# A change to a kernel

A Trainium2 kernel in Tile. Each change is traced through the code before it is run; then its result is given, and at the end why.

## The inputs

From the reference program:

~~~python
D_MODEL = 1024
BATCH = 1
SEQ = 256
DEPTH = 2
D_FF = 2816
DSA_HEADS = 4
DSA_HEAD_DIM = 128
IDX_HEADS = 8
IDX_DIM = 64
TOPK_MAX = 256
RWKV_HEADS = 8
RWKV_HEAD_DIM = 64
RWKV_WIDTH = RWKV_HEADS * RWKV_HEAD_DIM
DECAY_LORA = 64
AAA_LORA = 64
GATE_LORA = 128
RWKV_GN_EPS = 64e-5
DIFF_HEADS = 4
DIFF_QK_DIM = 64
DIFF_V_DIM = 2 * DIFF_QK_DIM
N_BRANCH = 3
BRANCH_WIDTH = 512
Q_BLOCK = 128
NORM_EPS = 1e-6
A_QKV = DSA_HEADS * DSA_HEAD_DIM
A_IQ = IDX_HEADS * IDX_DIM
DSA_SEGMENTS = (A_QKV, A_QKV, A_QKV, A_IQ, IDX_DIM, IDX_HEADS)
RWKV_SEGMENTS = (RWKV_WIDTH, RWKV_WIDTH, RWKV_WIDTH, DECAY_LORA, AAA_LORA, GATE_LORA)
DIFF_SEGMENTS = (DIFF_HEADS * 2 * DIFF_QK_DIM, DIFF_HEADS * 2 * DIFF_QK_DIM, DIFF_HEADS * DIFF_V_DIM)
GATE_COLS = N_BRANCH * D_MODEL
GROUP_SEGMENTS = (sum(DSA_SEGMENTS), sum(RWKV_SEGMENTS), sum(DIFF_SEGMENTS), GATE_COLS)
D_IN = sum(GROUP_SEGMENTS)
RWKV_STREAM = sum(RWKV_SEGMENTS)
kernel_name = 'hybrid_dsa_rwkv7_diffattn_block'
~~~

The reference program's inputs, by name, type and shape:

~~~text
x: float32 [1, 256, 1024]
ffn1_norm_pre: float32 [2, 1024]
ffn1_norm_post: float32 [2, 1024]
ffn1_w_gate: float32 [2, 1024, 2816]
ffn1_w_up: float32 [2, 1024, 2816]
ffn1_w_down: float32 [2, 2816, 1024]
mix_norm_pre: float32 [2, 1024]
mix_norm_post: float32 [2, 1024]
w_in: float32 [2, 1024, 8520]
rwkv_mu: float32 [2, 1792]
rwkv_w0: float32 [2, 512]
rwkv_w_up: float32 [2, 64, 512]
rwkv_a0: float32 [2, 512]
rwkv_a_up: float32 [2, 64, 512]
rwkv_g_up: float32 [2, 128, 512]
rwkv_k_k: float32 [2, 512]
rwkv_k_a: float32 [2, 512]
rwkv_r_k: float32 [2, 512]
rwkv_ln_w: float32 [2, 512]
rwkv_ln_b: float32 [2, 512]
diff_lambda_q1: float32 [2, 64]
diff_lambda_k1: float32 [2, 64]
diff_lambda_q2: float32 [2, 64]
diff_lambda_k2: float32 [2, 64]
diff_subln: float32 [2, 128]
w_branch: float32 [2, 3, 512, 1024]
w_out: float32 [2, 1024, 1024]
ffn2_norm_pre: float32 [2, 1024]
ffn2_norm_post: float32 [2, 1024]
ffn2_w_gate: float32 [2, 1024, 2816]
ffn2_w_up: float32 [2, 1024, 2816]
ffn2_w_down: float32 [2, 2816, 1024]
~~~

## The kernel

This version passes the check below. Parts that the changes do not touch are left out, as marked.

~~~python
import math
from contextlib import ExitStack, contextmanager
import numpy as np
import concourse.bass as bass
from concourse import mybir
F32 = mybir.dt.float32
F32R = mybir.dt.float32r
I32 = mybir.dt.int32
AF = mybir.ActivationFunctionType
OP = mybir.AluOpType
AX = mybir.AxisListType
D = 1024
T = 256
DEPTH = 2
FF = 2816
EPS = 1e-6
RING = 4
EXTRA = 7
WARM = 13, 6
LAG = 2
PLACE = {"ffn1": 8, "mix": 48, "ffn2": 8}
GN_EPS = 64e-5
CDEC = math.exp(-0.5)
C_Q, C_K, C_V, C_QI, C_KI = 0, 512, 1024, 1536, 2048
C_RW = 2120
C_DQ, C_DK, C_DV = 3912, 4424, 4936
C_G = 5448
NEG = -1.0e30
LOW = -3.0e38
USED = -3.4e38
class Block:
    def __init__(self, tc, ins, out, ctx):
        self.tc, self.nc, self.ins, self.out = tc, tc.nc, ins, out
        self.cst = self.pool(ctx, "cst")
        self.xp = self.pool(ctx, "xp")
        self.x = [None, None]
        self.hp = self.pool(ctx, "hp")
        self.rawp = self.pool(ctx, "rawp", 2)
        self.pool(ctx, "line").tile([128, 16], F32, name="line")
        self.ring = self.pool(ctx, "ring", RING)
# ... lines 41 to 45 left out
        self.pool(ctx, "line2").tile([128, 8], F32, name="line")
        self.dr = self.pool(ctx, "dr", 2, space=bass.MemoryType.DRAM)
        self.acc = self.pool(ctx, "acc", 3, space=bass.MemoryType.PSUM)
# ... lines 49 to 56 left out
    def pool(self, ctx, name, bufs=1, **kw):
        if "space" not in kw:
            kw["reuse_waits"] = "tile"
        return ctx.enter_context(self.tc.tile_pool(name=name, bufs=bufs, **kw))
    def pn(self):
        return self.tc.high_priority(offset=6000000)
    def p0(self):
        return self.tc.high_priority(offset=4000000)
    def pe(self):
        return self.tc.high_priority(offset=3000000)
    def p1(self):
        return self.tc.high_priority(offset=2000000)
    @contextmanager
    def behind(self, *ins):
        with ExitStack() as c:
            for i in ins:
                if i is not None:
                    c.enter_context(self.tc.issue_after(i.ins))
            yield
    def bank(self, pool, name="ps"):
        return pool.tile([128, 512], F32, name=name, tag="b")
    def wide(self):
        self.turn += 1
        return self.bank((self.acc, self.rwp)[self.turn % 2])
    def constants(self):
        nc, c = self.nc, self.cst
        def t(shape, name, dt=F32):
            return c.tile(shape, dt, name=name)
        jz = self.gbp.tile([128, D], F32, name="jf", tag="gb")
# ... lines 86 to 90 left out
        def cmp(name, op):
            m = t([128, 128], name)
            nc.vector.tensor_scalar(m, jf, 0.0, None, op0=op)
            return m
# ... lines 95 to 105 left out
        def blk(d, m):
            nc.gpsimd.memset(m, 1.0)
            v = m.rearrange("p (b c) -> p b c", c=d)
            nb = 128 // d
            nc.gpsimd.affine_select(out=v, in_=v, compare_op=OP.is_ge, fill=0.0, base=0,
                                    pattern=[[-d, nb], [0, d]], channel_multiplier=1)
            nc.gpsimd.affine_select(out=v, in_=v, compare_op=OP.is_ge, fill=0.0, base=d - 1,
                                    pattern=[[d, nb], [0, d]], channel_multiplier=-1)
            return m
# ... lines 115 to 127 left out
        def causal(name, keep, fill):
            m = t([128, 256], name)
            nc.gpsimd.memset(m, keep)
            nc.gpsimd.affine_select(out=m[:, 128:256], in_=m[:, 128:256], compare_op=OP.is_ge, fill=fill, base=0,
                                    pattern=[[-1, 128]], channel_multiplier=1)
            return m
        self.cmS = causal("cmS", 0.0, LOW)
        t([128, 8], "line")
    def keep_warm(self, n):
        with self.pn(), self.behind(self.tr):
            ps = self.bank(self.acc)
            for _ in range(n):
                self.nc.tensor.matmul(ps, self.zero[:, :128], self.zero, start=True, stop=True)
    def tick(self):
        for job in list(self.jobs):
            with self.p1(), self.behind(self.last, self.small):
                if next(job, job) is job:
                    self.jobs.remove(job)
    def drain(self, *jobs):
        while any(j in self.jobs for j in jobs):
            self.tick()
    def start(self, job):
        self.jobs.append(job)
        return job
    def mm(self, *a, **k):
        self.small = self.nc.tensor.matmul(*a, **k)
    def tpose(self, *a, **k):
        self.small = self.nc.tensor.transpose(*a, **k)
    def load(self, src, k, n):
        raw = self.rawp.tile([128, 2048], F32, name="raw", tag="raw")
        r = raw[:, :k * n].rearrange("p (k n) -> p k n", n=n)
        with self.p0():
            cut = k if self.dma is not None else k // 2
            for a, b in ((0, cut), (cut, k)):
                if a < b:
                    self.dma = self.nc.sync.dma_start(r[:, a:b], src[a * 128:b * 128].rearrange("(k p) n -> p k n", p=128))
        if self.after_load is not None:
            f, self.after_load = self.after_load, None
            with self.behind(self.dma):
                f()
        return r
    def split(self, src, k, n, pool=None):
        pool = pool or self.ring
        hi = pool.tile([128, 1024], F32R, name="wh", tag="wh")[:, :k * n].rearrange("p (k n) -> p k n", n=n)
        lo = pool.tile([128, 1024], F32R, name="wl", tag="wl")[:, :k * n].rearrange("p (k n) -> p k n", n=n)
        with self.p0(), self.behind(*(self.first if self.last is None else ())):
            pair = self.split_to(hi, lo, src)
        if self.last is None:
            self.first = pair
        return hi, lo
    def split_to(self, hi, lo, src):
        return self.nc.scalar.copy(hi, src), self.nc.vector.tensor_sub(lo, src, hi.bitcast(F32))
    def mm3(self, ps, xh, xl, wh, wl, first, last, weights_stationary):
        mm = self.nc.tensor.matmul
        if weights_stationary:
            mm(ps, wh, xl, start=first, stop=False)
            mm(ps, wh, xh, start=False, stop=False)
            self.last = mm(ps, wl, xh, start=False, stop=last)
        else:
            mm(ps, xl, wh, start=first, stop=False)
            mm(ps, xh, wh, start=False, stop=False)
            self.last = mm(ps, xh, wl, start=False, stop=last)
    def run_skew(self, steps, head=0, tail=0):
        n = len(steps)
        order = [(t, i, None) for t in range(2) for i in range(head)]
        order += [(t, i, None) for i in range(head, n - tail) for t in range(2)]
        order += [(t, i, b) for t in range(2) for b in range(2) for i in range(n - tail, n)]
        held = {}
        for j, (t, i, b) in enumerate(order):
            if self.later and (head and j == head - 1 or tail and j == len(order) - 2):
                self.later.pop(0)()
            if i not in held:
                wait = RING <= i < head or i >= n - tail
                held[i] = steps[i][0](self.extra if wait else self.ring)
            steps[i][1](t, held[i], b)
            self.tick()
    def steps_b(self, rows, n, ksteps, xk, psum, done=None):
# ... lines 205 to 207 left out
        def mk(k0):
            def ld(pool):
                if k0 % (2 * per) == 0:
                    kk = min(2 * per, ksteps - k0)
                    raws[0] = self.load(rows(k0, kk), kk, n)
                o = k0 % (2 * per)
                return self.split(raws[0][:, o:o + per, :], per, n, pool)
            def go(t, w, only):
                if k0 == 0:
                    ps[t] = [psum() for _ in range(nb)]
                for kk in range(per):
                    xh, xl = xk(k0 + kk, t)
                    for b in range(nb) if only is None else (only,):
                        c0, c1 = b * 512, min(n, b * 512 + 512)
                        self.mm3(ps[t][b][:, :c1 - c0], xh, xl, w[0][:, kk, c0:c1], w[1][:, kk, c0:c1],
                                 k0 + kk == 0, k0 + kk == ksteps - 1, False)
                if k0 + per == ksteps and done is not None and only in (None, nb - 1):
                    done(t, ps[t])
            return ld, go
# ... lines 227 to 229 left out
    def load_a(self, w, c0, n):
        return self.load(w[:, c0:c0 + n], 8, n)
    def gemm_a(self, raw, n, ps):
        for j in range((n + 127) // 128):
            m = min(128, n - j * 128)
            wh, wl = self.split(raw[:, :, j * 128:j * 128 + m], 8, m)
            for k in range(8):
                self.mm3(ps[:m, j * 256:(j + 1) * 256], self.hh[:, k, :], self.hl[:, k, :],
                         wh[:, k, :], wl[:, k, :], k == 0, k == 7, True)
                if k % 8 == 7:
                    self.tick()
# ... lines 241 to 254 left out
    def bcast(self, row, n, pool, tag, name):
        g = pool.tile([128, n], F32, name=name, tag=tag)
        with self.p0(), self.behind(self.dma):
            self.nc.sync.dma_start(g, bass.AP(tensor=row.tensor, offset=row.offset, ap=[[0, 128], [1, n]]))
        return g
    def rstd(self, parts, width):
        nc = self.nc
        ss = self.st.tile([128, 2], F32, name="ss")
        s = 1.0 / math.sqrt(width)
        for i, p in enumerate(parts):
            j = self.sq.tile([128, 512], mybir.dt.bfloat16, name="junk")
            nc.scalar.activation(j, p, AF.Square, scale=s, accum_out=ss[:, i:i + 1])
        r = self.st.tile([128, 1], F32, name="rstd")
        nc.gpsimd.tensor_scalar(r, ss[:, 0:1], ss[:, 1:2], EPS, op0=OP.add, op1=OP.add)
        nc.gpsimd.tensor_tensor(r, r, self.mhalf[:, 0:1], op=OP.pow)
        return r
    def pre_norm(self, t):
        nc = self.nc
        if not self.phases:
            return
        if t == 0:
# ... lines 276 to 281 left out
        with self.pn():
            xs = [self.x[t][:, h * 512:(h + 1) * 512] for h in range(2)]
            r = self.rstd(xs, D)
            for h in range(2):
                xn = self.junk.tile([128, 512], F32, name="xn")
                nc.vector.scalar_tensor_tensor(xn, xs[h], r, g[:, h * 512:(h + 1) * 512], op0=OP.mult, op1=OP.mult)
                xns.append(xn)
        def rest():
            with self.pn(), self.behind(self.last):
                for h in range(2):
                    ps = self.bank(self.atp).rearrange("p (k c) -> p k c", c=128)
                    for k in range(4):
                        self.tr = nc.tensor.transpose(ps[:, k, :], xns[h][:, k * 128:(k + 1) * 128], self.ident)
                    sl = (slice(None), slice(h * 4, h * 4 + 4), slice(t * 128, t * 128 + 128))
                    pair = self.split_to(self.hh[sl], self.hl[sl], ps)
                if self.last is None:
                    self.first = pair
# ... lines 299 to 302 left out
    def new_h(self):
        o = PLACE[self.phases[0][0]]
        self.h = self.hp.tile([128, 16 * T + 40], F32R, name="h")[:, o - 8:o - 8 + 16 * T].rearrange(
            "p (k a c) -> p k a c", k=8, a=2)
        self.hl, self.hh = self.h[:, :, 0, :], self.h[:, :, 1, :]
    def hx(self, k, t):
        s = slice(t * 128, t * 128 + 128)
        return self.hh[:, k, s], self.hl[:, k, s]
    def post_norm(self, t, ps, g, factor):
        nc = self.nc
        with self.pn():
            r = self.rstd(ps, D)
            ys = []
            for h in range(2):
                y = self.junk.tile([128, 512], F32, name="xn")
                nc.vector.scalar_tensor_tensor(y, ps[h], factor, g[:, h * 512:h * 512 + 512], op0=OP.mult, op1=OP.mult)
                ys.append(y)
            for h, y in enumerate(ys):
                s = slice(h * 512, h * 512 + 512)
                nc.vector.scalar_tensor_tensor(self.x[t][:, s], y, r, self.x[t][:, s], op0=OP.mult, op1=OP.add)
                if not self.phases:
                    nc.sync.dma_start(self.out[0, t * 128:t * 128 + 128, s], self.x[t][:, s])
        self.pre_norm(t)
    def ffn(self, l, p, ctx):
# ... lines 327 to 331 left out
        gh = [gp.tile([128, 2, T], F32R, name=f"gh{i}") for i in range(11)]
        gl = [gp.tile([128, 2, T], F32R, name=f"gl{i}") for i in range(11)]
        gate = {}
        def gate_done(t, ps):
            gate[t] = ps[0]
        def up_done(t, ps):
            with self.p1():
                a = self.junk.tile([128, 512], F32, name="xn")
                nc.scalar.activation(a, gate[t], AF.Silu)
                nc.vector.tensor_mul(a, a, ps[0])
                tr = self.bank(self.atp).rearrange("p (k c) -> p k c", c=128)
                for k in range(4):
                    nc.tensor.transpose(tr[:, k, :], a[:, k * 128:(k + 1) * 128], self.ident)
                for q in range(2):
                    s = slice(t * 128, t * 128 + 128)
                    self.split_to(gh[q][:, :, s], gl[q][:, :, s], tr[:, 2 * q:2 * q + 2, :])
        def rows(w):
            return lambda k0, k: w[k0 * 128:(k0 + k) * 128, 0:512]
        acc = self.wide
        self.run_skew(self.steps_b(rows(wg), 512, 8, self.hx, acc, gate_done)
                      + self.steps_b(rows(wu), 512, 8, self.hx, acc, up_done), head=8 if self.last is not None else 4)
        for b in range(2, 11):
            rg = self.load_a(wg, b * 256, 256)
            ru = self.load_a(wu, b * 256, 256)
            a, u = self.junk.tile([128, 512], F32, name="xn"), up.tile([128, 512], F32, name="un")
# ... lines 357 to 364 left out
        def gx(k, t):
            s = slice(t * 128, t * 128 + 128)
            return gh[k // 2][:, k % 2, s], gl[k // 2][:, k % 2, s]
        self.run_skew(self.steps_b(lambda k0, k: wd[k0 * 128:(k0 + k) * 128, :], D, 22, gx, acc,
                                   lambda t, ps: self.post_norm(t, ps, gpost, 0.5)), tail=EXTRA)
    def params(self, l):
        nc, ins, prm = self.nc, self.ins, self.prm
        rows = self.ep.tile([128, 512], F32, name="prow", tag="s")[:34, :128]
        r = 0
        with self.p0(), self.behind(self.dma):
# ... lines 375 to 377 left out
            self.wau = prm.tile([128, 512], F32, name="wau")
            nc.sync.dma_start(self.wau[0:64, :], ins["rwkv_w_up"][l])
            nc.sync.dma_start(self.wau[64:128, :], ins["rwkv_a_up"][l])
            self.gup = prm.tile([128, 512], F32, name="gup")
# ... lines 382 to 386 left out
        lq = self.ep.tile([128, 512], F32, name="lq", tag="s")[:, :256].rearrange("p (a c) -> p a c", c=64)
# ... lines 388 to 391 left out
        with self.p1():
            ps = self.bank(self.atp)
            nc.tensor.transpose(ps[:, :34], rows, self.ident[:34, :34])
            col = prm.tile([128, 34], F32, name="col")
# ... lines 396 to 398 left out
            self.omu = prm.tile([128, 14], F32, name="omu")
            nc.vector.tensor_scalar(self.omu, self.mu, -1.0, 1.0, op0=OP.mult, op1=OP.add)
            self.oka = prm.tile([128, 4], F32, name="oka")
            nc.vector.tensor_scalar(self.oka, self.k_a, -1.0, 1.0, op0=OP.mult, op1=OP.add)
            self.rkb = prm.tile([128, 4, 2], F32, name="rkb")
            nc.vector.tensor_tensor(self.rkb, self.bones[:, None, :].to_broadcast([128, 4, 2]),
                                    self.r_k[:, :, None].to_broadcast([128, 4, 2]), op=OP.mult)
            pr = self.ep.tile([128, 512], F32, name="lpr", tag="s")[:, :128].rearrange("p (a c) -> p a c", c=64)
            lv = lq.rearrange("p (a b) c -> p a b c", b=2)
            nc.vector.tensor_tensor(pr, lv[:, :, 0, :], lv[:, :, 1, :], op=OP.mult)
            e = prm.tile([128, 2], F32, name="lam2")
            nc.vector.tensor_reduce(e, pr, axis=AX.X, op=OP.add)
            self.lam2 = e
    def mixer(self, l, ctx):
# ... lines 413 to 416 left out
        for t in range(2):
            d = self.dr.tile([128, D], F32, name=f"xd{t}")
            nc.sync.dma_start(d, self.x[t])
            xd.append(d)
        acc = lambda: self.bank(self.acc)
        va, vd = (self.xp.tile([128, 2, 512], F32, name=n, tag=tag) for n, tag in (("va", "x0"), ("vd", "x1")))
        def rows(c0):
            return lambda k0, k: w[k0 * 128:(k0 + k) * 128, c0:c0 + 512]
        def keep(dst):
            def f(t, ps):
                with self.pe():
                    nc.scalar.copy(dst[:, t, :], ps[0])
            return f
        wb = ins["w_branch"][l]
        gates, mx, kept = {}, {}, {}
        def gate(n, t, h):
            if n != 1 and (n, h) != (0, 0):
                return self.ep.tile([128, 512], F32, name="g", tag="s")
            key, o = (n, t if n == 1 else 0), h if n == 1 else t
            if not o:
                kept[key] = (self.tp.tile([128, 1024], F32, name="g1", tag="qk", bufs=4) if n == 1 else
                             self.xp.tile([128, 1024], F32, name="g0", tag="x0"))
            return kept[key][:, o * 512:o * 512 + 512]
        def gate_steps(n, h, acc=acc):
            def gate_done(t, ps):
                with self.pe():
                    gates[n, t, h] = gate(n, t, h)
                    nc.scalar.copy(gates[n, t, h], ps[0])
            return self.steps_b(rows(C_G + n * D + h * 512), 512, 8, self.hx, acc, gate_done)
        self.ep = self.pool(ctx, "ep", 10, side="right")
        with ExitStack() as c0:
            self.extra = self.pool(c0, "extra", 3)
            self.run_skew(self.steps_b(rows(C_V), 512, 8, self.hx, self.wide, keep(va))
                          + gate_steps(2, 0, self.wide), head=8)
        self.yp = self.pool(ctx, "yp")
        self.y2 = self.pool(ctx, "y2")
        c2 = ExitStack()
        c2.__enter__()
        self.tp = self.pool(c2, "tp", 2)
        c1 = ExitStack()
        c1.__enter__()
        self.rs = self.pool(c1, "rs", 2, side="right")
        self.lp = self.pool(c1, "lp", 12, side="right")
        self.arp = self.pool(c1, "arp", 4, side="right")
        self.params(l)
        def cols(c0, tag):
            d = self.tp.tile([128, 4, T], F32, name=tag, tag="qk", bufs=4)
            for b in range(2):
                raw = self.load_a(w, c0 + b * 256, 256)
                ps = acc()
                self.gemm_a(raw, 256, ps)
                with self.pe():
                    nc.scalar.copy(d[:, 2 * b:2 * b + 2, :], ps.rearrange("p (j c) -> p j c", c=T))
            return d
        self.gp = None
        st = {}
        st["qi"] = cols(C_QI, "qi")
        raw = self.load_a(w, C_KI, 72)
        ps = acc()
        self.gemm_a(raw, 72, ps)
        with self.pe():
            st["kw"] = self.tp.tile([128, 512], F32, name="kw", tag="rl", bufs=1)[:72, :T]
            nc.scalar.copy(st["kw"], ps[:72, :T])
        dsa = self.start(self.dsa(st, va))
        rwkv = self.rwkv_in(w, l, st)
        st["q"] = cols(C_Q, "q")
        st["k"] = cols(C_K, "k")
        self.run_skew(self.steps_b(rows(C_DV), 512, 8, self.hx, acc, keep(vd)))
        st["dq"] = cols(C_DQ, "dq")
        while "scored" not in st:
            self.tick()
        st["dk"] = cols(C_DK, "dk")
        diff = self.start(self.diff(st, vd))
        def pieces(y):
            return lambda k, t: tuple(p[k // 2][:, k % 2, t * 128:t * 128 + 128] for p in y)
        def proj_steps(n, y, prev=None, keep=False, last=False, acc=acc):
            def proj_done(h):
                def f(t, ps):
                    with self.p1():
                        g = gates[n, t, h]
                        nc.vector.tensor_mul(g, g, ps[0])
                        if prev is not None:
                            p = gates[prev, t, h]
                            nc.vector.tensor_add(p if keep else g, g, p)
                        if last:
                            tr = self.bank(self.atp).rearrange("p (k c) -> p k c", c=128)
                            for k in range(4):
                                nc.tensor.transpose(tr[:, k, :], g[:, k * 128:(k + 1) * 128], self.ident)
                            mx[t, h] = [self.ep.tile([128, 4, 128], F32R, name=n, tag="s") for n in ("mh", "ml")]
                            self.split_to(*mx[t, h], tr)
                return f
            out = []
            for h in range(2):
                src = lambda k0, k, h=h: wb[n, k0 * 128:(k0 + k) * 128, h * 512:h * 512 + 512]
                out += self.steps_b(src, 512, 4, pieces(y), acc, proj_done(h))
            return out
        def open_gates(*ns):
            for (n, _, _), g in gates.items():
                if n in ns:
                    nc.scalar.activation(g, g, AF.Sigmoid)
        for n, h in ((0, 0), (0, 1), (1, 0), (1, 1), (2, 1)):
            self.run_skew(gate_steps(n, h))
            if (n, h) == (1, 0):
                with self.p1():
                    open_gates(0)
        self.run_skew(proj_steps(0, st["ya"]))
        self.drain(rwkv)
        c1.__exit__(None, None, None)
        self.gp = self.pool(ctx, "gp", side="right")
        yb = self.new_y(self.gp)
        with self.p1():
            for i in range(2):
                self.split_to(yb[0][i], yb[1][i], st["yb"][:, 2 * i:2 * i + 2, :])
        with self.p1(), self.behind(self.exp):
            open_gates(1, 2)
        self.run_skew(proj_steps(1, yb, prev=0, keep=True))
        self.drain(dsa, diff)
        for t in range(2):
            self.x[t] = self.xp.tile([128, D], F32, name=f"xr{t}", tag=f"x{t}")
            nc.sync.dma_start(self.x[t], xd[t])
        gpost = self.bcast(ins["mix_norm_post"][l], D, self.gbp, "gb", "gpost")
        c2.__exit__(None, None, None)
        self.extra = self.pool(ctx, "extra", EXTRA)
        steps = proj_steps(2, st["yc"], prev=0, last=True, acc=self.wide)
        wo = ins["w_out"][l]
        steps += self.steps_b(lambda k0, k: wo[k0 * 128:(k0 + k) * 128, :], D, 8,
                              lambda k, t: tuple(p[:, k % 4, :] for p in mx[t, k // 4]), self.wide,
                              lambda t, ps: self.post_norm(t, ps, gpost, 1.0))
        self.run_skew(steps, tail=EXTRA)
    def new_y(self, pool):
        return [[pool.tile([128, 2, T], F32R, name=n, tag="y", bufs=8 if pool is self.gp else 4) for _ in range(2)]
                for n in ("yh", "yl")]
    def softmax(self, lm, n, S, name):
        nc = self.nc
        nm = self.st.tile([128, 4], F32, name="nm" + name)
        sm = self.st.tile([128, 4], F32, name="sm" + name)
        nc.vector.tensor_reduce(nm[:, :n], lm, axis=AX.X, op=OP.max, negate=True)
        for i in range(n):
            self.exp = nc.scalar.activation(lm[:, i, :], lm[:, i, :], AF.Exp, bias=nm[:, i:i + 1], accum_out=sm[:, i:i + 1])
        nc.vector.reciprocal(sm[:, :n], sm[:, :n])
        return sm
    def dsa(self, st, va):
        nc = self.nc
        qi, kw = st["qi"], st["kw"]
        ki = self.tp.tile([128, T], F32, name="ki", bufs=1)
        ps = self.bank(self.atp)
        self.mm(ps[:, :T], self.id2, kw[0:64, :], start=True, stop=True)
        nc.scalar.copy(ki, ps[:, :T])
        wi = self.tp.tile([128, 2, 8], F32, name="wi", bufs=1)
        ps = self.bank(self.atp)
        for t in range(2):
            self.tpose(ps[:, t * 8:t * 8 + 8], kw[64:72, t * 128:t * 128 + 128], self.ident[64:72, 64:72])
        nc.scalar.mul(wi, ps[:, :16].rearrange("p (t h) -> p t h", h=8), 8 ** -0.5)
        sel = []
        for t in range(2):
            S = 128 * (t + 1)
            o = 256 - S
            ts = slice(t * 128, t * 128 + 128)
            sc = self.tp.tile([128, S], F32, name="sc", tag="sc", bufs=2)
            for g in range(2):
                yield
                pss = [self.bank(self.atp)[:, :2 * S].rearrange("p (j s) -> p j s", s=S) for _ in range(2)]
                for j in range(2):
                    for b in range(2):
                        rw = slice(b * 64, b * 64 + 64)
                        self.mm(pss[b][:, j, :], qi[rw, 2 * g + j, ts], ki[rw, :S], start=True, stop=True)
                for b, ps in enumerate(pss):
                    rl = self.tp.tile([128, 512], F32, name="rl", tag="rl", bufs=1)[:, :2 * S].rearrange("p (j s) -> p j s", s=S)
                    nc.scalar.activation(rl, ps, AF.Relu, scale=0.125)
                    for j in range(2):
                        src = self.cmS[:, o:] if g == b == j == 0 else sc
                        head = 2 * (2 * g + j) + b
                        nc.vector.scalar_tensor_tensor(sc, rl[:, j, :], wi[:, t, head:head + 1], src,
                                                       op0=OP.mult, op1=OP.add)
            for _ in range(8):
                m8 = self.st.tile([128, 8], F32, name="m8")
                nc.vector.max(m8, sc)
                nc.vector.match_replace(sc, m8, sc, USED)
            nc.vector.tensor_scalar(sc, sc, USED, NEG, op0=OP.not_equal, op1=OP.mult)
            nc.vector.tensor_add(sc, sc, self.cmS[:, o:])
            sel.append(sc)
        st["scored"] = True
        while "k" not in st:
            yield
        q, k = st["q"], st["k"]
        pt0 = self.tp.tile([128, 4, T], F32, name="pt0", tag="pt0", bufs=1)
        pt1 = self.tp.tile([128, 4, 128], F32, name="pt1", tag="pt1", bufs=1)
        for t in range(2):
            S = 128 * (t + 1)
            ts = slice(t * 128, t * 128 + 128)
            lm = self.tp.tile([128, 1024], F32, name="lm", tag="lm", bufs=1)[:, :4 * S].rearrange("p (j s) -> p j s", s=S)
            for h2 in range(2):
                yield
                ps = self.bank(self.atp)[:, :2 * S].rearrange("p (j s) -> p j s", s=S)
                for j in range(2):
# ... lines 612 to 615 left out
            for h in range(4):
                nc.scalar.mul(lm[:, h, :], lm[:, h, :], rs[:, h:h + 1])
            for _ in range(LAG + t):
                yield
            for s in range(t + 1):
# ... lines 621 to 636 left out
    def diff(self, st, vd):
        nc = self.nc
        while "attended" not in st:
            yield
        q, k = st["dq"], st["dk"]
# ... lines 642 to 645 left out
        lam = self.prm.tile([128, 1], F32, name="lam")
        nc.vector.tensor_scalar(lam, e[:, 0:1], e[:, 1:2], self.li, op0=OP.subtract, op1=OP.add)
        for t in range(2):
            S = 128 * (t + 1)
            o = 256 - S
            ts = slice(t * 128, t * 128 + 128)
            pt0 = self.tp.tile([128, 4, 128], F32, name="dpt0", tag="pt0", bufs=1)
            pt1 = self.tp.tile([128, 4, 128], F32, name="dpt1", tag="pt1", bufs=1) if t else None
            for h2 in range(2):
                lm = self.tp.tile([128, 1024], F32, name="lm", tag="lm", bufs=1)[:, :4 * S].rearrange(
# ... lines 656 to 667 left out
                for j in range(2):
                    p0, p1 = lm[:, j, :], lm[:, 2 + j, :]
                    nc.vector.tensor_scalar(p1, p1, rs[:, 2 + j:3 + j], lam, op0=OP.mult, op1=OP.mult)
                    nc.vector.scalar_tensor_tensor(p0, p0, rs[:, j:j + 1], p1, op0=OP.mult, op1=OP.subtract)
                for _ in range(2 * LAG):
                    yield
                for s in range(t + 1):
# ... lines 675 to 686 left out
            ss = self.st.tile([128, 4], F32, name="dss")
            for h in range(4):
                j = self.sq.tile([128, 512], mybir.dt.bfloat16, name="junk")
                nc.scalar.activation(j[:, :128], ps[:, h, :], AF.Square, scale=128 ** -0.5, accum_out=ss[:, h:h + 1])
            nc.vector.tensor_scalar_add(ss, ss, EPS)
            nc.gpsimd.tensor_tensor(ss, ss, self.mhalf[:, :4], op=OP.pow)
            yt = self.junk.tile([128, 512], F32, name="yt", tag="xn").rearrange("p (h c) -> p h c", c=128)
            for h in range(4):
                nc.vector.scalar_tensor_tensor(yt[:, h, :], ps[:, h, :], ss[:, h:h + 1], self.sub,
                                               op0=OP.mult, op1=OP.mult)
            yts.append(yt)
            yield
        for _ in range(2 * LAG):
            yield
        while self.gp is None:
            yield
        y = st["yc"] = self.new_y(self.gp)
        for t, yt in enumerate(yts):
            yield
            ps = self.bank(self.atp).rearrange("p (h c) -> p h c", c=128)
            for h in range(4):
                self.tpose(ps[:, h, :], yt[:, h, :], self.ident)
            for i in range(2):
                sl = (slice(None), slice(None), slice(t * 128, t * 128 + 128))
                self.split_to(y[0][i][sl], y[1][i][sl], ps[:, 2 * i:2 * i + 2, :])
    def rwkv_in(self, w, l, st):
        nc = self.nc
        def shifted(dst, m0):
            raw = self.load_a(w, C_RW + m0 * 128, 256)
            ps = self.bank(self.acc)
            self.gemm_a(raw, 256, ps)
            with self.pe():
                for j in range(2):
                    z, p = dst[j], ps[:, j * T:(j + 1) * T]
                    nc.scalar.mul(z, p, self.omu[:, m0 + j:m0 + j + 1])
                    nc.vector.scalar_tensor_tensor(z[:, 1:T], p[:, 0:T - 1], self.mu[:, m0 + j:m0 + j + 1], z[:, 1:T],
                                                   op0=OP.mult, op1=OP.add)
        wa = self.rs.tile([128, T], F32, name="wa", bufs=1)
        sg = self.rs.tile([128, T], F32, name="sg", bufs=1)
        shifted([wa, sg], 12)
        strip = self.rs.tile([128, 16, 16], F32, name="strip", tag="q", bufs=8)
        halves = [dict(hf=hf, sg=sg) for hf in range(2)]
        self.start(self.rwkv_lora(halves, wa, sg))
        for hf, h in enumerate(halves):
            for n, m0 in (("k", 4), ("v", 8), ("r", 0)):
                d = self.ep.tile([128, 2, T], F32, name=n, tag="s")
                shifted([d[:, 0, :], d[:, 1, :]], m0 + 2 * hf)
                h[n] = d
            if hf == 0:
                self.start(self.rwkv_pre(h, strip))
        def job():
            yield from self.rwkv_pre(halves[1], strip)
            while "ready" not in halves[0]:
                yield
            Z = yield from self.rwkv_solve(list(zip(halves[0]["up"], halves[1]["up"])), strip)
            yield from self.rwkv(halves, Z, l, st)
        return self.start(job())
    def rwkv_lora(self, halves, wa, sg):
        nc = self.nc
        nc.scalar.activation(wa[0:64, :], wa[0:64, :], AF.Tanh)
        nc.scalar.activation(sg, sg, AF.Sigmoid)
        for hf, h in enumerate(halves):
            yield
            if hf:
                pair = self.yp.tile([128, 4, T], F32, name="lora", tag="yb")
                h["sw"], h["a"] = pair[:, 0:2, :], pair[:, 2:4, :]
            else:
                for n in ("sw", "a"):
                    h[n] = self.ep.tile([128, 2, T], F32, name=n, tag="s")
            pss = [self.bank(self.rwp).rearrange("p (j c) -> p j c", c=T) for _ in range(2)]
            for j in range(2):
                pr = 2 * hf + j
                for ps, rows in zip(pss, (slice(0, 64), slice(64, 128))):
                    self.mm(ps[:, j, :], self.wau[rows, pr * 128:pr * 128 + 128], wa[rows, :],
                                     start=True, stop=True)
            for dst, ps, bias in ((h["sw"], pss[0], self.w0), (h["a"], pss[1], self.a0)):
                for j in range(2):
                    nc.scalar.activation(dst[:, j, :], ps[:, j, :], AF.Sigmoid, bias=bias[:, 2 * hf + j:2 * hf + j + 1])
    def rwkv_pre(self, h, strip):
        nc = self.nc
        hf, r, k, v, sw, a = (h[n] for n in ("hf", "r", "k", "v", "sw", "a"))
        E = lambda name: self.ep.tile([128, 2, T], F32, name=name, tag="s")
        vt = h["vt"] = self.rs.tile([128, 2, 256], F32, name="vt", bufs=2)
        ps = self.bank(self.rwp).rearrange("p (c j x) -> p c j x", c=2, j=2)
        for c in range(2):
            for j in range(2):
                self.tpose(ps[:, c, j, :], v[:, j, c * 128:c * 128 + 128], self.ident)
        nc.scalar.copy(vt, ps.rearrange("p c j x -> p c (j x)"))
        kk, sq = E("kk"), E("sq")
        kks = [self.k_k[:, 2 * hf + j:2 * hf + j + 1] for j in range(2)]
        for j in range(2):
            nc.scalar.activation(sq[:, j, :], k[:, j, :], AF.Square, scale=kks[j])
        for j in range(2):
            nc.scalar.mul(kk[:, j, :], k[:, j, :], kks[j])
        for _ in range(LAG):
            yield
        nb = self.bank(self.rwp)
        for c in range(2):
            for j in range(2):
                self.mm(nb[:, c * 4 + j * 2:c * 4 + j * 2 + 2], sq[:, j, c * 128:c * 128 + 128], self.bones,
                                 start=True, stop=True)
        rn = self.st.tile([128, 8], F32, name="rn")
        nc.vector.tensor_scalar_max(rn, nb[:, :8], 1e-24)
        nc.gpsimd.tensor_tensor(rn, rn, self.mhalf, op=OP.pow)
        rnb = [self.rs.tile([128, 256], F32, name="rnb", tag="q", bufs=8) for _ in range(2)]
        for c in range(2):
            nc.gpsimd.tensor_copy(rnb[c].rearrange("p (h x) -> p h x", x=64),
                                  rn[:, c * 4:c * 4 + 4, None].to_broadcast([128, 4, 64]))
        kp = E("kp")
        for j in range(2):
            i = 2 * hf + j
            nc.vector.tensor_scalar(kp[:, j, :], a[:, j, :], self.k_a[:, i:i + 1], self.oka[:, i:i + 1],
                                    op0=OP.mult, op1=OP.add)
        nc.vector.tensor_mul(kp, kp, k)
        rk = E("rk")
        nc.vector.tensor_mul(rk, r, kp)
        for _ in range(2 * LAG):
            yield
        nb = self.bank(self.rwp)
        for c in range(2):
            for j in range(2):
                self.mm(nb[:, c * 4 + j * 2:c * 4 + j * 2 + 2], rk[:, j, c * 128:c * 128 + 128],
                                 self.rkb[:, 2 * hf + j, :], start=True, stop=True)
        bn = h["bn"] = self.rs.tile([128, 8], F32, name="bn", bufs=2)
        nc.vector.tensor_copy(bn, nb[:, :8])
        cs = E("cs")
        for j in range(2):
            for c in range(2):
                s = slice(c * 128, c * 128 + 128)
                nc.vector.tensor_tensor_scan(cs[:, j, s], self.one.to_broadcast([128, 128]), sw[:, j, s], 0.0,
                                             op0=OP.mult, op1=OP.add)
        cm = self.rs.tile([128, 4], F32, name="cm", bufs=2)
        c4 = cs.rearrange("p j (c x) -> p (j c) x", x=128)
        nc.vector.tensor_copy(cm, c4[:, :, 63])
        nc.vector.tensor_tensor(c4, c4, cm[:, :, None].to_broadcast([128, 4, 128]), op=OP.subtract)
        nc.vector.tensor_sub(sw, cs, sw)
        sp = h["sp"] = self.rs.tile([128, 2], F32, name="sp", bufs=2)
        cmv = cm.rearrange("p (j c) -> p j c", c=2)
        dsum = self.rs.tile([128, 2], F32, name="dsum", bufs=2)
        nc.vector.tensor_add(dsum, cs[:, :, 127], cmv[:, :, 1])
        yield
        ps = self.bank(self.rwp).rearrange("p (j c) -> p j c", c=T)
        for j in range(2):
            for c in range(2):
                self.tpose(ps[:, j, c * 128:c * 128 + 128], rnb[c][:, j * 128:j * 128 + 128], self.ident)
        nc.vector.tensor_mul(kk, kk, ps)
        nc.vector.tensor_mul(a, a, kk)
        nc.scalar.activation(sp, dsum, AF.Exp, scale=-CDEC)
        e2 = E("e2")
        nc.scalar.activation(e2, cs, AF.Exp, scale=CDEC)
        nc.scalar.activation(sw, sw, AF.Exp, scale=-CDEC)
        nc.scalar.activation(cs, cs, AF.Exp, scale=-CDEC)
        bk = self.gbp.tile([128, 2, 2, T], F32, name=f"bk{hf}", tag="gb")
        beta, kappa = h["beta"], h["kappa"] = bk[:, 0], bk[:, 1]
        nc.vector.tensor_mul(beta, a, e2)
        ar = h["ar"] = [self.arp.tile([128, 2, 2, 128], F32, name=f"ar{c}", tag="s") for c in range(2)]
        for c in range(2):
            s = slice(c * 128, c * 128 + 128)
            nc.vector.scalar_tensor_tensor(ar[c][:, :, 0, :], kk[:, :, s], -1.0, sw[:, :, s], op0=OP.mult, op1=OP.mult)
        for _ in range(2 * LAG):
            yield
        h["up"] = [self.lp.tile([128, 4, 128], F32, name=f"up{i}", tag="s") for i in range(3)]
        yield
        pss = [self.bank(self.rwp).rearrange("p (u x) -> p u x", x=128) for _ in range(2)]
        for u in range(4):
            c, j = u // 2, u % 2
            for b in range(2):
                rw = slice(b * 64, b * 64 + 64)
                self.mm(pss[b][:, u, :], ar[c][rw, j, 0, :], beta[rw, j, c * 128:c * 128 + 128], start=True, stop=True)
        for b, ps in enumerate(pss):
            if b:
                yield
            L = self.lp.tile([128, 4, 128], F32, name="L", tag="s")
            nc.vector.tensor_tensor(L, ps, self.mstrict[:, None, :].to_broadcast([128, 4, 128]), op=OP.mult)
            tmp = self.lp.tile([128, 4, 128], F32, name="tmp", tag="s")
            nc.vector.tensor_tensor(tmp, L, self.diag16[:, None, :].to_broadcast([128, 4, 128]), op=OP.mult)
            q = 2 * hf + b
            nc.vector.tensor_reduce(strip[:, 4 * q:4 * q + 4, :], tmp.rearrange("p u (g x) -> p u x g", x=16),
                                    axis=AX.X, op=OP.add)
            for i, up in enumerate(h["up"]):
                d = 16 << i
                nc.gpsimd.tensor_copy(up[:, 2 * b:2 * b + 2].rearrange("p v (e b x) -> p (v e) b x", e=2, x=d),
                                      L.rearrange("p u (b h x) -> p u b h x", h=2, x=d)[:, :, :, 0, :])
        nc.vector.tensor_mul(kappa, kp, e2)
        for c in range(2):
            s = slice(c * 128, c * 128 + 128)
            nc.vector.tensor_tensor(ar[c][:, :, 1, :], r[:, :, s], cs[:, :, s], op=OP.mult)
        h["ready"] = True
    def rwkv_solve(self, Ls, strip):
        nc = self.nc
        S = lambda name: self.rs.tile([128, 16, 16], F32, name=name, tag="q", bufs=8)
        d1 = self.dr.tile([16, 128, 16], F32, name="d1")
        nc.sync.dma_start(d1.rearrange("u t c -> t u c"), strip)
        lb, X, XT, pr = S("lb"), S("X"), S("XT"), S("pr")
        nc.sync.dma_start(lb, d1.rearrange("u (b i) c -> (u b) i c", i=16))
        nc.vector.memset(X, 0.0)
        nc.vector.memset(X.rearrange("p i c -> p (i c)")[:, 0:256:17], 1.0)
        for i in range(1, 16):
            p = pr[:, :i, :i]
            nc.vector.tensor_tensor(p, X[:, :i, :i].rearrange("p j c -> p c j"),
                                    lb[:, i:i + 1, :i].to_broadcast([128, i, i]), op=OP.mult)
            nc.vector.tensor_reduce(X[:, i, :i], p, axis=AX.X, op=OP.add)
            if i % 2 == 0:
                    yield
        nc.vector.tensor_copy(XT, X.rearrange("p i c -> p c i"))
        d2 = self.dr.tile([16, 128, 16], F32, name="d2")
        nc.sync.dma_start(d2.rearrange("u (b i) c -> (u b) i c", i=16), XT)
        zs = S("zs")
        nc.sync.dma_start(zs, d2.rearrange("u t c -> t u c"))
        d3 = self.dr.tile([1024, 16], F32, name="d3")
        nc.sync.dma_start(d3.rearrange("(b i) c -> b i c", i=16), X[0:128:2])
        xs = self.rs.tile([128, 8, 16], F32, name="xs", tag="q", bufs=8)
        nc.sync.dma_start(xs, d3.rearrange("(v p) c -> p v c", p=128))
        d16 = self.diag16.rearrange("p (b x) -> p b x", x=16)[:, None, :, :].to_broadcast([128, 4, 8, 16])
        even = self.even.rearrange("p b h x -> p (b h) x")[:, None].to_broadcast([128, 4, 8, 16])
        Zs, Ts = [], []
        for _ in range(LAG):
            yield
        for q in range(4):
            Zs.append(self.ep.tile([128, 4, 128], F32, name="Z", tag="s"))
            with self.behind(self.attended):
                nc.vector.tensor_tensor(Zs[q].rearrange("p u (g x) -> p u g x", x=16),
                                        zs[:, 4 * q:4 * q + 4, None, :].to_broadcast([128, 4, 8, 16]), d16, op=OP.mult)
            if q > 1:
                Ts.append(self.ep.tile([128, 4, 128], F32, name="T", tag="s"))
                nc.vector.tensor_tensor(Ts[-1].rearrange("p v (g x) -> p v g x", x=16),
                                        xs[:, 4 * q - 8:4 * q - 4, None, :].to_broadcast([128, 4, 8, 16]), even, op=OP.mult)
            yield
        for i, mask in enumerate(self.lev):
            d = 16 << i
            half = lambda x, h: x.rearrange("p u (b h x) -> p u b h x", h=2, x=d)[:, :, :, h, :]
            flat = lambda x, n: x[:, 2 * n:2 * n + 2].rearrange("p v (e b x) -> p (v e) b x", e=2, x=d)
            Ws = []
            for g in range(2):
                yield
                if i:
                    zc = self.ep.tile([128, 4, 128], F32, name="zc", tag="s")
                    for e in range(2):
                        nc.scalar.copy(flat(zc, e), half(Zs[2 * g + e], 0))
                    ps = self.bank(self.rwp).rearrange("p (v x) -> p v x", x=128)
                    for n in range(4):
                        self.tpose(ps[:, n, :], zc[:, n, :], self.ident)
                    nc.scalar.copy(Ts[g], ps)
                ps = self.bank(self.rwp).rearrange("p (v x) -> p v x", x=128)
                for n in range(4):
                    u = 2 * (n % 2)
                    self.mm(ps[:, n, :], Ls[i][g][:, n, :], half(Zs[2 * g + n // 2][:, u:u + 2], 1),
                                     start=True, stop=True)
                W = self.lp.tile([128, 4, 128], F32, name="W", tag="s")
                nc.vector.tensor_tensor(W, ps, mask[:, None].to_broadcast([128, 4, 128]), op=OP.mult)
                Ws.append(W)
            for g in range(2):
                yield
                m = 64 if i == 2 else 128
                ps = self.bank(self.rwp).rearrange("p (v x) -> p v x", x=128)
                for n in range(4):
                    self.mm(ps[:, n, :], Ts[g][:, n, :], Ws[g][:, n, :], start=True, stop=True)
                for e in range(2):
                    z = half(Zs[2 * g + e][:m], 1)
                    nc.vector.tensor_add(z, z, flat(ps[:m], e))
        return Zs
    def rwkv(self, halves, Z, l, st):
        nc = self.nc
        L4 = lambda name: self.lp.tile([128, 512], F32, name=name, tag="s")
        Q = lambda name: self.rs.tile([128, 256], F32, name=name, tag="q", bufs=8)
        psb = lambda: self.bank(self.rwp)
        for hf, h in enumerate(halves):
            yield
            ps = psb().rearrange("p (b j x) -> p b j x", b=2, j=2)
            for b, src in enumerate((h["beta"], h["kappa"])):
                for j in range(2):
                    self.tpose(ps[:, b, j, :], src[:, j, 0:128], self.ident)
            h["bk"] = L4("bk").rearrange("p (b j x) -> p b j x", b=2, j=2)
            nc.scalar.copy(h["bk"], ps)
            h["ln"] = L4("ln").rearrange("p (a x) -> p a x", a=2)
            h["ytr"], h["mb"] = [], []
            for i, n in enumerate(("ln_w", "ln_b")):
                row = self.ins[f"rwkv_{n}"][l, hf * 256:hf * 256 + 256]
                nc.sync.dma_start(h["ln"][:, i, :], bass.AP(tensor=row.tensor, offset=row.offset, ap=[[0, 128], [1, 256]]))
            pss = [psb().rearrange("p (u x) -> p u x", x=128) for _ in range(2)]
            for u in range(4):
                c, j = u // 2, u % 2
                for b in range(2):
                    rw = slice(b * 64, b * 64 + 64)
                    self.mm(pss[b][:, u, :], h["beta"][rw, j, c * 128:c * 128 + 128], h["ar"][c][rw, j, 1, :],
                                     start=True, stop=True)
            for ps in pss:
                m = L4("mb").rearrange("p (u x) -> p u x", x=128)
                nc.vector.tensor_tensor(m, ps, self.mT[:, 1:2].to_broadcast([128, 4, 128]), op=OP.mult)
                h["mb"].append(m)
        for c in range(2):
            s = slice(c * 128, c * 128 + 128)
            for hf, h in enumerate(halves):
                yield
                ar, kappa = h["ar"][c], h["kappa"]
                h["lk"] = []
                pss = [psb().rearrange("p (j a x) -> p j a x", j=2, a=2) for _ in range(2)]
                for j in range(2):
                    for b in range(2):
                        rw = slice(b * 64, b * 64 + 64)
                        self.mm(pss[b][:, j], kappa[rw, j, s], ar[rw, j], start=True, stop=True)
                for ps in pss:
                    m = L4("lk").rearrange("p (j a x) -> p j a x", j=2, a=2)
                    nc.vector.tensor_tensor(m, ps, self.mT[:, None].to_broadcast([128, 2, 2, 128]), op=OP.mult)
                    h["lk"].append(m)
            for hf, h in enumerate(halves):
                yield
                ar, vt, lk = h["ar"][c], h["vt"], h["lk"]
                ps = psb()[:, :256]
                for j in range(2):
                    if c:
                        self.mm(ps[:, j * 128:j * 128 + 128], ar[:, j, 0, :], h["S1"][:, j, :],
                                         start=True, stop=False)
                    for p in range(2):
                        o = slice(j * 128 + p * 64, j * 128 + p * 64 + 64)
                        self.mm(ps[:, o], lk[p][:, j, 0, :], vt[:, c, o], start=c == 0, stop=c == 0 or p == 1)
                h["R"] = Q("R")
                nc.scalar.copy(h["R"], ps)
            for hf, h in enumerate(halves):
                yield
                ps = psb()[:, :256]
                for u in range(4):
                    o = slice(u * 64, u * 64 + 64)
                    self.mm(ps[:, o], Z[2 * hf + u % 2][:, 2 * c + u // 2, :], h["R"][:, o], start=True, stop=True)
                h["U"] = Q("U")
                nc.scalar.copy(h["U"], ps)
            if c == 0:
                for hf, h in enumerate(halves):
                    yield
                    bk, U, vt = h["bk"], h["U"], h["vt"]
                    ps = psb()[:, :256].rearrange("p (j x) -> p j x", x=128)
                    for j in range(2):
                        js = slice(j * 128, j * 128 + 128)
                        self.mm(ps[:, j, :], bk[:, 0, j, :], U[:, js], start=True, stop=False)
                        self.mm(ps[:, j, :], bk[:, 1, j, :], vt[:, 0, js], start=False, stop=True)
                    h["S1"] = Q("S1").rearrange("p (j x) -> p j x", x=128)
                    for j in range(2):
                        nc.vector.scalar_tensor_tensor(h["S1"][:, j, :], ps[:, j, :], h["sp"][:, j:j + 1], self.bd,
                                                       op0=OP.mult, op1=OP.mult)
            for hf, h in enumerate(halves):
                yield
                ar, vt, lk, mb, U, bn, ln = (h["ar"][c], h["vt"], h["lk"], h["mb"], h["U"], h["bn"], h["ln"])
                ps = psb()[:, :256]
                for j in range(2):
# ... lines 1031 to 1039 left out
                mean = self.st.tile([128, 4], F32, name="mean")
# ... lines 1041 to 1046 left out
                var = self.st.tile([128, 4], F32, name="var")
# ... lines 1048 to 1059 left out
                h["ytr"].append(yc)
        for _ in range(2 * LAG):
            yield
        y = st["yb"] = self.yp.tile([128, 4, T], F32, name="yb", tag="yb")
# ... lines 1064 to 1070 left out
def hybrid_block(tc, ins, out, phases=None):
    nc = tc.nc
    with ExitStack() as ctx:
# ... lines 1074 to 1077 left out
        def load_x(t):
            b.x[t] = b.xp.tile([128, D], F32, name=f"x{t}", tag=f"x{t}")
            with b.p0():
                nc.sync.dma_start(b.x[t], x[t * 128:t * 128 + 128, :])
        def second():
            with b.behind(*b.first):
                b.pre_norm(1)
            b.later.pop()()
# ... lines 1086 to 1097 left out
_INS = ["x", "ffn1_norm_pre", "ffn1_norm_post", "ffn1_w_gate", "ffn1_w_up", "ffn1_w_down", "mix_norm_pre",
# ... lines 1099 to 1102 left out
_OUTS = [((1, T, D), "float32")]
def kernel(**inputs):
# ... lines 1105 to 1111 left out
    for name in _INS:
        a = _np.ascontiguousarray(inputs[name])
        arrays[f"in_{name}_dram"] = a
        args[name] = nc.dram_tensor(f"in_{name}_dram", a.shape, _mybir.dt.from_np(a.dtype), kind="ExternalInput").ap()
    outs = []
    for i, (shape, dtype) in enumerate(_OUTS):
        dt = _mybir.dt.from_np(_np.dtype(dtype))
        outs.append(nc.dram_tensor(f"out_{i}_dram", shape, dt, kind="ExternalOutput").ap())
# ... lines 1120 to 1124 left out
~~~

## The check

Each version is built for the chip and then run in the instruction-level simulator with its race detector on. The run must end, and the outputs must be finite and agree with the reference within bounds. A version can fail by a data race, a semaphore race, a deadlock, NaN or inf, wrong values, a read of memory that it has not written, or a refusal by the build. The simulator fills memory that was never written with NaN and refuses most reads of bytes that still belong to an earlier tile. Tile gives a tile its slot at its first write; tiles of one tag take their slots in the order in which the code first writes them, while other ready work may be reordered; a deadlock over slots is found when the kernel is built. The race detector takes semaphore waits and drains, with what follows from them, as order. Queue order serves between TensorE's matmuls and transposes, except in the row-tile case below; on another engine it does not order a compute instruction's write after an earlier compute instruction's read, whatever the distance. It also counts as data races, when nothing orders them, two engines on one PSUM bank and 32-partition quadrant, reads included; two matmuls from different row tiles of one tiling mode into one bank and quadrant; and two Pool instructions in which different Q7 cores both read or both write the same 16 partitions, the cores being counted from each operand's start partition. A wait on an engine's compute instruction covers its earlier compute instructions. Most reads of SBUF or PSUM bytes last written under another tensor's name are refused, padding included.

## Change 1, to the kernel above

~~~diff
--- before.py
+++ after.py
@@ -778,7 +778,7 @@
             nc.scalar.activation(sq[:, j, :], k[:, j, :], AF.Square, scale=kks[j])
         for j in range(2):
             nc.scalar.mul(kk[:, j, :], k[:, j, :], kks[j])
-        for _ in range(LAG):
+        for _ in range(LAG + 1):
             yield
         nb = self.bank(self.rwp)
         for c in range(2):
@@ -900,7 +900,7 @@
         d16 = self.diag16.rearrange("p (b x) -> p b x", x=16)[:, None, :, :].to_broadcast([128, 4, 8, 16])
         even = self.even.rearrange("p b h x -> p (b h) x")[:, None].to_broadcast([128, 4, 8, 16])
         Zs, Ts = [], []
-        for _ in range(LAG):
+        for _ in range(2 * LAG):
             yield
         for q in range(4):
             Zs.append(self.ep.tile([128, 4, 128], F32, name="Z", tag="s"))
@@ -935,6 +935,8 @@
                 W = self.lp.tile([128, 4, 128], F32, name="W", tag="s")
                 nc.vector.tensor_tensor(W, ps, mask[:, None].to_broadcast([128, 4, 128]), op=OP.mult)
                 Ws.append(W)
+            if not i:
+                yield
             for g in range(2):
                 yield
                 m = 64 if i == 2 else 128
~~~

### Trace

1. The hunks:
 - Hunk 1, `rwkv_pre`: the wait between writing `sq`/`kk` and the `nb` matmuls grows from 2 to 3 yields, in both halves. No shape changes, but the tick at which later `ep` tiles (tag "s", 10 slots) and `rwp` banks are first written moves.
 - Hunk 2, `rwkv_solve`: the wait before `Z`/`T` grows from 2 to 4 yields (`ep` again).
 - Hunk 3, `rwkv_solve`: one more yield at level 0, between the `W` tiles and the update of `Z`.

2. Hunk 1, clock. `gemm_a` with n=256 runs j=0,1 and ticks at k==7, so each `shifted` gives two ticks. `start(self.rwkv_pre(h, strip))` for half 0 comes before the k, v, r of half 1, which give six ticks. `self.start(job())` follows those, so the job's first call falls in the same tick as call 7 of half 0's job, and later in the list.

3. Half 0's calls before the change: call 1 writes `sq`, `kk`; call 3 writes `kp`, `rk`; four yields follow; call 7 runs the `rk` matmuls and writes `cs`. The job's first call then writes `sq1`, `kk1`. The order of first writes is r1, cs, sq1, kk1.
 After the change: calls 1, 2, 3 yield; call 4 writes `kp`, `rk`; calls 4 to 7 yield; call 8 writes `cs`. The job's first call still goes with call 7. The order is now r1, sq1, kk1, cs, e2, kp1, rk1.

4. Which `ep` tiles are held? `gate_steps(2, 0, self.wide)` put two gates in `ep`, since `n != 1 and (n, h) != (0, 0)`; `proj_steps(2, ...)` reads them at the end. `rwkv_lora` puts half 0's sw and a in `ep`; half 1's go to `yp`. prow, lq and lpr end in `params`.
 After v1 is written the held tiles are g, g, sw, a, r, kk, kp, rk, k1, v1: ten. v0 ended with its transposes, sq with the first `nb` matmuls, k with `tensor_mul(kp, kp, k)`.

5. Does r1 find a slot? In the old order either v1 or rk frees without r1: the transposes of `v[:, j, ...]` and the `rk` matmuls need only PSUM. r1 takes one and cs the other, making g, g, sw, a, r, kk, kp, k1, r1, cs. The old count closes there at ten.
 Next, sq1 and kk1 take the slots of kk and sw, which end at `scalar_tensor_tensor(ar[c]..., kk, -1.0, sw)`; cs is already present, so that instruction can run without e2. e2 takes sq1's slot after its `nb` matmuls, and the old order goes on.

6. New order. r1 takes v1's slot, sq1 takes rk's. kk1 must wait for sq1, whose `nb` matmuls read only `sq` and `bones`; those are placed behind the rnb transposes, which do not need cs either. At the most favourable, kk1 gets that slot. Held: g, g, sw, a, r, kk, kp, k1, r1, kk1, again ten, with cs next in the tag's order.

7. Can any of the ten end before cs is written?
 - sw: `tensor_sub(sw, cs, sw)` and then the exp and ar; needs cs.
 - kk: its last read is ar with the exponentiated sw; needs cs.
 - a: its last read is `tensor_mul(beta, a, e2)`; e2 is an exp of cs.
 - r: read by `tensor_tensor(ar[c][:, :, 1, :], r, cs)`; needs cs.
 - kp: read by `tensor_mul(kappa, kp, e2)`; needs cs.
 - k1: its last read is `tensor_mul(kp, kp, k)` of half 1, into kp1, which stands behind cs and e2 in the tag.
 - r1: read for rk1 and ar, later still.
 - kk1: read after the rnb product of half 1, and finally by ar with half 1's sw, made from cs1, also later in the tag.
 - the two gates: read by `open_gates(1, 2)` and the last projection; the latter comes only after `self.drain(rwkv)` in the code and reads what these chains produce.
 None can, so eleven tiles must live together in ten slots.

8. Could reordering save it? Other ready work may move, but tiles of one tag keep their written order, so cs cannot pass kk1. Engine choice and priorities do not alter the count. The left-out parts of `mixer` and `params` could only add users of `ep`; the pool itself is printed as `self.pool(ctx, "ep", 10, side="right")`.

9. Hunks 2 and 3. They move Z, T and the level-0 update later; values are unchanged, as each yield only returns to `tick`. The `drain(rwkv)` loop ticks until the job ends, and `diff` waits on `self.gp`. No earlier fault comes from them.

10. Weighing: no operand or value is altered, so wrong numbers or races are not expected to come first. The slot cycle of steps 6 and 7 holds on every schedule that keeps the tag's order, and would be met while the kernel is built. The forecast is a deadlock over the `ep` slots at `cs` of half 0.

Verdict before the run: it deadlocks (chance of passing: 5 in 100).

### Result

The version deadlocked.

~~~text
DeadlockException: Deadlock detected!
Tile cs_2838 (needed by I-2839, InstTensorScalarPtr from kernel.py::816) is waiting for a slot of tag 's' of pool 'ep' (bufs=10); all of that tag's slots are held by a_2341, g_1871, g_1924, k_2535, kk_2574, kk_2797, kp_2684, r_2471, r_2694, sw_2340.
Tile xr1_4769 (needed by I-4770, InstDMACopy from kernel.py::536) is waiting for a slot of tag 'x1' of pool 'xp' (bufs=1); all of that tag's slots are held by vd_1759.
Tile g0_3712 (needed by I-3713, InstTensorCopy from kernel.py::444) is waiting for a slot of tag 'x0' of pool 'xp' (bufs=1); all of that tag's slots are held by va_1758.
Tile ps_3773 (needed by I-3774, InstMatmult from kernel.py::187) is waiting for a slot of tag 'b' of pool 'acc' (bufs=3); all of that tag's slots are held by ps_3617, ps_3629, ps_3766.
Tile wh_3960 (needed by I-3962, InstTensorCopy from kernel.py::179) is waiting for a slot of tag 'wh' (without tag= or offset=, a tile's tag is its name) of pool 'ring' (bufs=4); all of that tag's slots are held by wh_3762, wh_3787, wh_3828, wh_3892.
Tile raw_4170 (needed by I-4171, InstDMACopy from kernel.py::163) is waiting for a slot of tag 'raw' (without tag= or offset=, a tile's tag is its name) of pool 'rawp' (bufs=2); all of that tag's slots are held by raw_3958, raw_4048.
If the tiles on a line above must be live at the same time, raise bufs= for their tag or give some of them another tag.
  line 1122, in kernel: with _tile.TileContext(nc) as tc:
~~~

## Trying a fix

Steps 6 and 7 found it: `cs_2838` is refused by their ten, with `kk_2797` as kk1. A repair must bring `cs` back to call 7. The same slip likely threatens the last `zc`: hunks 2 and 3 put it three ticks later, behind both (0, 1) gates.

~~~diff
--- before.py
+++ after.py
@@ -801,5 +801,5 @@
         rk = E("rk")
         nc.vector.tensor_mul(rk, r, kp)
-        for _ in range(2 * LAG):
+        for _ in range(2 * LAG - 1):
             yield
         nb = self.bank(self.rwp)
@@ -887,5 +887,5 @@
                                     lb[:, i:i + 1, :i].to_broadcast([128, i, i]), op=OP.mult)
             nc.vector.tensor_reduce(X[:, i, :i], p, axis=AX.X, op=OP.add)
-            if i % 2 == 0:
+            if i % 3 == 0:
                     yield
         nc.vector.tensor_copy(XT, X.rearrange("p i c -> p c i"))
~~~

The wait after `rk` gives back hunk 1's yield, so `cs` precedes sq1 again. The solve loop yields five times, not seven, offsetting hunk 2. With hunk 3 the last `zc` falls in job tick 38; the first (0, 1) gate, likely traced after 38 ticks, still follows it. Otherwise six gates and solver tiles could overfill ten slots. The margin is thin and left-out lines could hold another `ep` user, but the order matches the passing kernel. Chance of passing: 87 in 100.

The patched version passed the check.

The run confirms that both edits together cure the fault for the check; the patched version was not run on a chip. It gives up one `yield` after `rk` and two in the solve loop. The second edit rests on tick counts through left-out lines, and no run tested either edit alone. "six gates" is wrong for the last `zc`: without the second edit, four gates, four `Z`, two `T` and `zc` make eleven. "A repair must bring `cs` back to call 7" is too strict: an eleventh `ep` slot, space permitting, might also serve, but no run tested it.

## Why change 1 failed

The stated check rule decides the case: tiles of one tag are first written in code order, so `cs`, which hunk 1 put behind half 1's `sq` and `kk`, cannot pass them, although its write would let held tiles end. A cycle arises when each holder's last read needs the waiting tile or one placed behind it.

Before the change, half 0 wrote `cs` before half 1's first `ep` tiles of the same tick, because its job stands earlier in the list. No dependency between the two jobs kept that order.

On a chip. The build stops while the instructions are being ordered, so no program exists and nothing reaches a chip.

The trace in hindsight. The forecast was right, by the true cause. Steps 6 and 7 decided it, and they hold: step 6's list is exactly the ten holders printed, with `cs` the waiting tile.

The result bears out the assumption of step 6 that half 1's `sq` can release its slot to `kk`, since no `sq` is among the holders. It also bears out step 8's reliance on the printed lines, as every holder comes from printed code.

Step 9 checked values and earlier faults for hunks 2 and 3, but did not count `ep` slots at the later `zc`. The patched version keeps both hunks with fewer yields in the solve loop, so its pass does not show that they are harmless without that cut.

To carry over. When an added or removed `yield` shifts one interleaved job against another that shares a slot tag, rewrite the order of first writes and count the live tiles at each one. Ask whether any holder can end before the tile that now comes later in the tag.
